# A change to a kernel

A Trainium2 kernel in raw Bass. Each change is traced through the code before it is run; then its result is given, and at the end why.

## The inputs

From the reference program:

~~~python
D_MODEL = 1024
BATCH = 1
SEQ = 512
DEPTH = 1
MIX_WIDTH = D_MODEL
HGRN_WIDTH = MIX_WIDTH // 2
HGRN_HEADS = 4
HGRN_HEAD_DIM = HGRN_WIDTH // HGRN_HEADS
CONV_WIDTH = MIX_WIDTH - HGRN_WIDTH
CONV_GROUPS = 8
CONV_K = 3
FFN_CONV_K = 3
D_FF = 2816
CHUNK = 64
EPS = 1e-6
IN_COLS = 4 * HGRN_WIDTH + 3 * CONV_WIDTH
DEPTH_2 = 2
N_A_LAYERS = DEPTH_2 // 2
N_B_LAYERS = DEPTH_2 - N_A_LAYERS
POOL_WINDOWS = (2, 4, 8, 16)
N_POOL_GROUPS = len(POOL_WINDOWS)
POOL_GROUP = D_MODEL // N_POOL_GROUPS
N_HEADS = 16
QK_NOPE_DIM = 128
QK_ROPE_DIM = 64
QK_DIM = QK_NOPE_DIM + QK_ROPE_DIM
V_DIM = 128
Q_LORA_RANK = 256
KV_LORA_RANK = 128
ROPE_THETA = 10000.0
Q_BLOCK = 128
RMS_EPS = 1e-6
_drawn_inputs = setup_inputs
def setup_inputs(seed=0):
    out = dict(first_inputs(seed))
    for name, value in second_inputs(seed + 1).items():
        if name != "x":
            out[name + "_2"] = value
    return out
def setup_inputs(seed=0):
    import zlib
    import numpy as np
    out = dict(_drawn_inputs(seed))
    spreads = {}
    factors = {'ffn_pre_norm_2': 8.0,
     'mix_norm_2': 6.092,
     'ffn_post_norm_2': 8.0,
     'pool_scale_2': 5.784,
     'kv_in_norm_2': 8.0,
     'ckv_norm_2': 22.654,
     'q_lora_norm_2': 8.0,
     'final_norm_2': 8.042}
    for name, (base, spread) in spreads.items():
        noise = np.random.default_rng([zlib.crc32(name.encode()), seed]).standard_normal(out[name].shape)
        drawn = base * np.exp(spread * noise) if base else spread * noise
        out[name] = __import__('jax').numpy.asarray(drawn.astype(out[name].dtype))
    for name, factor in factors.items():
        out[name] = (out[name] * factor).astype(out[name].dtype)
    return out
~~~

## The kernel

This version passes the check below. Parts that the changes do not touch are left out, as marked.

~~~python
from contextlib import ExitStack
import concourse.bass as bass
from concourse import mybir
F32 = mybir.dt.float32
F32R = mybir.dt.float32r
BF16 = mybir.dt.bfloat16
U8 = mybir.dt.uint8
ACT = mybir.ActivationFunctionType
ALU = mybir.AluOpType
AX_X = mybir.AxisListType.X
P = 128
T = 512
# ... lines 13 to 15 left out
FT = FF // P
TC = T // P
UC = 256
UNIT = DT * UC
# ... lines 20 to 25 left out
RING = 4
LOG_EXP = "natural_log_exp_and_others"
LEVELS = [1, 2, 4, 8, 16, 32, 64]
QUARTERS = 4
# ... lines 30 to 37 left out
    COL[_name] = _at
    _at += _n
NVEC = _at
# ... lines 41 to 47 stand in the diff
    UB[_name], GB[_name] = _u, _g
    _u += _nu
    _g += _ng
UNITS = _u
MB, _m = {}, 0
for _name, _nk in [("w_out", 1), ("down0", 3), ("w_o", 2)]:
# ... lines 54 to 56 left out
CHUNKS = [2, 3, 3, 3]
# ... lines 58 to 60 left out
HT = T // 2
# ... lines 62 to 94 left out
def build(nc, A, out):
    ctx = ExitStack()
    with ctx:
        def sb(name, shape, dt=F32, where=ctx):
            return where.enter_context(nc.sbuf_tensor(name, shape, dt))
        def sem(name):
            return ctx.enter_context(nc.semaphore(name))
# ... lines 102 to 105 left out
        R = sb("R", [P, T])
        acc = sb("acc", [P, T])
        sq = sb("sq", [P, 2 * T])
        work = sb("work", [P, 6 * T])
# ... lines 110 to 115 left out
        perm = sb("perm", [P, P])
# ... lines 117 to 206 left out
        QN = sb("QN", [P, 4 * T], F32, at)
        VV = sb("VV", [P, TC * 512], F32, at)
        QRt = sb("QRt", [P, 2 * T], F32, at)
        Prb = sb("Prb", [P, 10 * P], F32, at)
        rope_q = sb("rope_q", [P, 2 * T], F32, at)
        ckhi = sb("ckhi", [P, T], F32R, at)
        cklo = sb("cklo", [P, T], F32R, at)
        cqhi = sb("cqhi", [P, QR * T], F32R, at)
        cqlo = sb("cqlo", [P, QR * T], F32R, at)
        PT = sb("PT", [P, 10 * P], F32, at)
# ... lines 217 to 222 stand in the diff
        ring, stat, misc = banks[:RING], banks[4], banks[5]
        bank_x, bank_y, bank_d = ([banks[b] for b in pair] for pair in ((0, 3), (1, 5), (2, 6)))
        plain_banks = [[banks[0:2], banks[2:4]], [banks[5:7], [banks[7], banks[4]]]]
        first_down, later_down = (0, 1, 2, 3, 4, 5, 6, 7), (0, 1, 2, 7, 4, 3, 5, 6)
        U_BANKS = (0, 1, 2, 7), (3, 5, 6, 0)
        Z_BANKS = 4, 7, 5, 6
# ... lines 229 to 240 left out
        cols_turned = sem("cols_turned")
        cols_ready = sem("cols_ready")
# ... lines 243 to 248 stand in the diff
        parts_used = sem("parts_used")
        groups_done = sem("groups_done")
        evacuated = sem("evacuated")
# ... lines 252 to 262 left out
        small_log = sem("small_log")
# ... lines 264 to 306 left out
        qrope_part = sem("qrope_part")
# ... lines 308 to 319 left out
        outlo_ready = sem("outlo_ready")
# ... lines 321 to 351 left out
        def tile(t, k, n=T):
            return t[:, k * n:(k + 1) * n] if isinstance(k, int) else t[:, bass.ds(k * n, n)]
# ... lines 354 to 390 left out
        def _(sp):
# ... lines 392 to 394 left out
            for j in range(4):
                sp.dma_start(xtok[:, :, j * UC:(j + 1) * UC], xin[:, :, j * UC:(j + 1) * UC]).then_inc(x_loaded[j], 16)
                sp.dma_start(slot(raw, 0)[:, 2 * j:2 * j + 2, :], win[:, 2 * j:2 * j + 2, 512:512 + UC]
                             ).then_inc(first_part[j] if j < 3 else raw_ready[0], 16)
            def load(n, s, pieces):
                if not (isinstance(n, int) and n < 2):
                    sp.wait_ge(wlo_ready[s], split_count(n, s) - 4)
                for dst, src in pieces[:-1]:
                    sp.dma_start(dst, src).then_inc(part_loaded, 16)
                    parts[0] += 16
                if len(pieces) > 1:
                    sp.wait_ge(part_loaded, parts[0])
                sp.dma_start(*pieces[-1]).then_inc(raw_ready[s], 16)
            parts = [0]
            for j, part in enumerate([1, 0, 5, 6, 4, 3, 2]):
# ... lines 410 to 413 left out
                if j == 0:
                    for name, n in VECTORS:
                        if COL[name]:
                            sp.dma_start(rows[COL[name]:COL[name] + n, 0:P], vector_rows(name)).then_inc(rows_loaded, 16)
                    taps = A["ffn_conv_w"].rearrange("a b (k p) -> (a b k) p", p=P)
                    sp.dma_start(rows[0:88, P:2 * P], taps[0:88]).then_inc(rows_loaded, 16)
                    sp.dma_start(rows[0:44, 2 * P:3 * P], taps[88:132]).then_inc(rows_loaded, 16)
                    for dst, name in ((wide_masks, "masks"), (wide_causal, "causal"), (perm, "perm")):
                        sp.dma_start(dst[:, :], A[name]).then_inc(consts_loaded, 16)
            def column_blocks(name, w, ksplit, unroll=False):
                nk = len(ksplit)
                for i in steps(sp, 2, unroll):
                    for b in range(2):
                        k0 = 0
                        for j, kt in enumerate(ksplit):
                            s = (b * nk + j) % 2
                            c0 = i * (2 * UC) + b * UC
                            src = w[:, k0:k0 + kt, c0:c0 + UC] if isinstance(c0, int) else \
# ... lines 432 to 464 left out
            sp.wait_ge(m7_done, strassen_no(1, FT // 2 - 1, 1) + 1)
            sp.dma_start(inv[:, :], A["inv_count"].to_broadcast([P, 4 * 16])).then_inc(inv_loaded, 16)
# ... lines 467 to 472 left out
            def load_rope_kv():
                sp.wait_ge(down_done, group_no(3, 0, 0))
                sp.dma_start(rope_kv[:, :], A["rope"]).then_inc(rope_kv_loaded, 16)
# ... lines 476 to 483 left out
            def quarter_weights(q):
                def cols_of(t):
                    return t[:, q * 512:(q + 1) * 512] if isinstance(q, int) else t[:, bass.ds(q * 512, 512)]
                def heads(t, e0, e1):
                    return uq[:, t, q * 4:(q + 1) * 4, e0:e1] if isinstance(q, int) else \
                        uq[:, t, bass.ds(q * 4, 4), e0:e1]
                sp.wait_ge(wlo_ready[0], split_count(q * 2 + UB["attn"], 0) - 4)
                if not isinstance(q, int):
                    sp.wait_ge(keys_split, 1)
                sp.dma_start(r0[:, 0:512], cols_of(uk)).then_inc(part_loaded, 16)
                sp.dma_start(r0[:, 512:1024], cols_of(uv)).then_inc(part_loaded, 16)
                sp.dma_start(r0[:, 1024:1536].rearrange("p (h e) -> p h e", h=4),
                             heads(0, 0, NOPE)).then_inc(part_loaded, 16)
                sp.dma_start(r0[:, 1536:2048].rearrange("p (h e) -> p h e", h=4),
                             heads(1, 0, NOPE)).then_inc(raw_ready[0], 16)
                sp.wait_ge(wlo_ready[1], split_count(q * 2 + (UB["attn"] + 1), 1) - 4)
                sp.dma_start(r1[:, 0:256].rearrange("p (h e) -> p h e", h=4),
                             heads(0, NOPE, NOPE + ROPE)).then_inc(rope_part_loaded, 16)
                sp.dma_start(r1[:, 256:512].rearrange("p (h e) -> p h e", h=4),
                             heads(1, NOPE, NOPE + ROPE)).then_inc(raw_ready[1], 16)
            quarter_weights(0)
            sp.wait_ge(down_done, group_no(4, 0, 0))
# ... lines 506 to 511 stand in the diff
            sp.dma_start(g_row[:, :], A["final_norm_2"].rearrange("(o d) -> o d", o=1).to_broadcast([P, D])
                         ).then_inc(g_row_loaded, 16)
            for c in range(TC):
                if c in (0, 2, 3):
                    sp.wait_ge(scaled_vec, (1, 0, 2, 3)[c])
                if c in (1, 3):
                    sp.wait_ge(scaled_act, (0, 1, 0, 2)[c])
                sp.dma_start(out[0, c * P:(c + 1) * P, :], ob[:, c * D:(c + 1) * D]).then_inc(stored, 16)
            sp.wait_ge(stored, 16 * TC)
        @block.gpsimd
        def _(pool):
            nc.gpsimd.memset(ones[:, :], 1.0).then_inc(ones_ready, 1)
            nc.gpsimd.memset(eps[:, :], EPS).then_inc(ones_ready, 1)
            def rope_lo(n):
                pool.wait_ge(whi_ready[1], split_count(n, 1))
                c = slice(UNIT, UNIT + 512)
                nc.gpsimd.tensor_tensor(wlo[:, c], raw[:, c], whi[:, c].bitcast(F32), ALU.subtract
                                        ).then_inc(wlo_ready[1], 4)
            def split_lo(n, s):
                pool.wait_ge(whi_ready[s], split_count(n, s))
                c = slice(s * UNIT, (s + 1) * UNIT)
                nc.gpsimd.tensor_tensor(wlo[:, c], raw[:, c], whi[:, c].bitcast(F32), ALU.subtract
                                        ).then_inc(wlo_ready[s], 4)
            def sum_squares(name, splits=()):
# ... lines 536 to 538 left out
                for k in range(1, ADDS[name] + 1):
                    if k == 4 and splits:
                        split_lo(splits[0], 1)
# ... lines 542 to 545 left out
                    nc.gpsimd.tensor_tensor(acc[:, :], a0, tile(sq, k % 2), ALU.add).then_inc(acc_added, 1)
            def unit_sums(m, i, h):
# ... lines 548 to 553 left out
                nc.gpsimd.tensor_tensor(s1, a21, a22, ALU.add).then_inc(adds_done[h], 1)
# ... lines 555 to 559 left out
            def ffn_sums(m):
                for pos in range(4):
                    n = 4 * (m - 1) + pos
                    t, last = t_sums[pos % 2], t_last[:, pos * HT:(pos + 1) * HT]
# ... lines 564 to 573 left out
                    nc.gpsimd.tensor_tensor(last, w[2], t[:, HT:2 * HT], ALU.subtract).then_inc(tsum_added, 1)
# ... lines 575 to 598 left out
            with pool.Fori(0, FT // 2) as i:
                split_lo(i * 2 + (UB["up0"] + 3), 1)
# ... lines 601 to 606 left out
            nc.gpsimd.tensor_tensor(at_ident, at_ident, ident[:, :], ALU.add).then_inc(span_added, 1)
            for w in range(4):
                pool.wait_ge(span_added, 2 + w)
                nc.gpsimd.tensor_tensor(span(w + 1)[:, 16:SPAN], span(w)[:, 16:SPAN],
                                        span(w)[:, 16 - (1 << w):SPAN - (1 << w)], ALU.add).then_inc(span_added, 1)
# ... lines 612 to 614 left out
            sum_squares("kv_pre1")
            ffn_sums(3)
            sum_squares("mix1")
# ... lines 618 to 625 stand in the diff
        @block.scalar
        def _(a):
            nc.scalar.preload_act_table_set(LOG_EXP)
            a.dma_start(ident[:, :], A["ident"]).then_inc(ident_loaded, 16)
            a.dma_start(rows[0:DT, 0:P], vector_rows(VECTORS[0][0])).then_inc(first_row_loaded, 16)
            def split_hi(n, s, signal=None, value=None):
                a.wait_ge(raw_ready[s], (n - s) * 8 + 16)
                if signal is not None:
                    a.wait_ge(signal, value)
                nc.scalar.activation(whi[:, s * UNIT:(s + 1) * UNIT], raw[:, s * UNIT:(s + 1) * UNIT],
                                     ACT.Copy).then_inc(whi_ready[s], 4)
            def half_hi(n, s, part, signal, value):
                a.wait_ge(raw_ready[s], (n - s) * 8 + 16)
                a.wait_ge(signal, value)
                c = slice(part * P, (part + 1) * P)
                nc.scalar.activation(slot(whi, s)[:, :, c], slot(raw, s)[:, :, c], ACT.Copy).then_inc(whi_ready[s], 2)
# ... lines 642 to 651 left out
            def xg_hi(signal, value, t, gain, k, w=None, dst=None):
                a.wait_ge(signal, value)
                nc.scalar.activation(tile(xghi if dst is None else dst, k), tile(t, k), ACT.Copy,
                                     scale=1.0 if gain is None else col(gain, k if w is None else w)
                                     ).then_inc(xghi_ready, 1)
            def first_weights(p):
# ... lines 658 to 661 left out
                c = slice(p * 512, (p + 1) * 512)
# ... lines 663 to 675 left out
            for p in (2, 3):
                c = slice(p * UNIT // 2, (p + 1) * UNIT // 2)
# ... lines 678 to 681 left out
            split_hi(2, 0, groups_done, GB["w_in"] + 2)
            def root(name, dst=None, sums=None):
                j = NORM[name]
                dst, sums = R[:, :] if dst is None else dst, stat[:, :] if sums is None else sums
                a.wait_ge(sums_ready, j + 1)
                nc.scalar.activation(dst, sums, ACT.Ln, bias=eps[:, :], scale=1.0 / D).then_inc(rstd_log, 1)
                a.wait_ge(rstd_log, j + 1)
                nc.scalar.activation(dst, dst, ACT.Exp, scale=-0.5).then_inc(rstd_ready, 1)
            smalls = [0]
            def root_of(t, sums, n, signal, value):
                smalls[0] += 1
                a.wait_ge(signal, value)
                nc.scalar.activation(t, sums, ACT.Ln, bias=eps[:, :], scale=1.0 / n).then_inc(small_log, 1)
                a.wait_ge(small_log, smalls[0])
# ... lines 696 to 741 left out
            def project(name, ksplit, norm, unroll=False, t=xT, limit=UNITS, after=None, seam=False):
                nk = len(ksplit)
                nc.scalar.preload_act_table_set(LOG_EXP)
                for i in steps(a, 2, unroll):
                    for b in range(2):
# ... lines 747 to 758 left out
                        for f in range(2):
# ... lines 760 to 766 left out
                            if seam:
                                a.wait_ge(groups_done, k + (GB[name] + 1))
                                src = ring[gr][:, :]
                            else:
                                a.wait_ge(evacuated, k + (GB[name] + 1))
                                src = tile(t, k)
                            nc.scalar.activation(tile(sq, f), src, ACT.Square).then_inc(square_ready, 1)
# ... lines 774 to 784 left out
            def up(m, norm=None, conv=False):
                name = f"up{m}"
                gb, hb = GB[name], FT * m
                def step(i, first):
# ... lines 789 to 795 left out
                    for f in range(2):
                        if conv:
                            a.wait_ge(evacuated, i * 4 + (gb + f + 1))
                            nc.scalar.activation(tile(Tt, f), tile(Ut, f), ACT.Copy,
                                                 scale=tap_col(i, 2, 0, f)).then_inc(tap_ready, 1)
                    for f in range(2):
                        if conv:
                            a.wait_ge(conv_ready, i * 4 + (f + 1))
                        else:
                            a.wait_ge(evacuated, i * 4 + (gb + f + 1))
                        nc.scalar.activation(tile(Tt, f), tile(Tt, f), ACT.Silu).then_inc(silu_ready, 1)
                    for f in range(2):
                        if conv:
                            a.wait_ge(evacuated, i * 4 + (gb + f + 3))
# ... lines 810 to 835 left out
            def fill_down(m, c, b):
# ... lines 837 to 842 left out
                dst = sxhi[b // 2][:, 0:w] if s else whi[:, (b // 2) * UNIT:(b // 2) * UNIT + w]
                nc.scalar.activation(dst, raw[:, s * UNIT:s * UNIT + w], ACT.Copy).then_inc(whi_ready[s], 4)
# ... lines 845 to 854 left out
            def keep(m, i, h, which):
                u = strassen_no(m, i, h)
                done, kept_, src, at_ = {
# ... lines 858 to 862 left out
                nc.scalar.activation(kept[h][:, at_ * HT:(at_ + 1) * HT], src, ACT.Copy).then_inc(kept_, 1)
# ... lines 864 to 953 left out
            def plain_tail(name, norm, gain, off=0, dst=None):
                def tail(m):
                    split_hi(UB[name], 0, down_done, group_no(m, 3, 4))
                    for k in range(DT):
                        xg_hi(down_taken, group_no(m, 3, k + 1), xT, gain, k, k + off, dst)
                        square(norm, k, xT)
                    split_hi(UB[name] + 1, 1, down_done, group_no(m, 3, 8))
# ... lines 961 to 970 left out
            for u in range(2):
# ... lines 972 to 975 left out
                split_hi(UB["pool"] + u + 2, u, u_done, 4 * (u + 1))
# ... lines 977 to 984 left out
            ffn(2, "post0", plain_tail("kv", "kv_pre1", "kv_in_norm_2", dst=xghi_kv), down_done, group_no(1, 3, 8))
            split_hi(UB["kv"] + 2, 0, groups_done, GB["kv"] + 2)
# ... lines 987 to 991 left out
            split_hi(UB["kv"] + 3, 1, groups_done, GB["kv"] + 4)
# ... lines 993 to 1000 left out
            def rope_hi(n, q, value):
                a.wait_ge(raw_ready[1], (n - 1) * 8 + 16)
                a.wait_ge(rope_part_loaded, q * 16 + 16)
                a.wait_ge(groups_done, value)
                c = slice(UNIT, UNIT + 512)
                nc.scalar.activation(whi[:, c], raw[:, c], ACT.Copy).then_inc(whi_ready[1], 4)
            def query_hi(j):
# ... lines 1008 to 1013 stand in the diff
            nc.scalar.activation(ckhi[:, :], Ut[:, 0:T], ACT.Copy).then_inc(latent_hi, 1)
            keys_hi(UB["attn"], 0, 1024, UNIT, 2)
            query_hi(0)
            rope_hi(UB["attn"] + 1, 0, GB["dq"] + 4)
            query_hi(1)
# ... lines 1019 to 1029 stand in the diff
                        e = 4 * h + i
                        a.wait_ge(negmax_ready, q * 16 + (e + 1))
                        c = 4 * (h % 2) + i
# ... lines 1033 to 1037 left out
                for h in range(4):
# ... lines 1039 to 1047 left out
                    a.wait_ge(turned_ready, q * 12 + (3 * h + 3))
                    nc.scalar.activation(PT[:, 7 * P:10 * P], banks[6][:, 0:3 * P], ACT.Copy).then_inc(turned_act, 1)
                    if h < 2:
# ... lines 1051 to 1056 stand in the diff
            def after_block(b):
                if b == 2:
                    return
                for pos in ((0,), (1,), (), (2, 3))[b]:
                    if pos > 1:
                        a.wait_ge(groups_done, GB["w_o"] + 8)
                    plain_act(4, pos)
            project("w_o", [8, 8], "post1", unroll=True, after=after_block)
# ... lines 1065 to 1068 left out
            ffn(4, "post1", last_tail, groups_done, GB["w_o"] + 8)
# ... lines 1070 to 1072 left out
            for c, d in ((1, slice(D, 2 * D)), (3, slice(3 * D + D // 2, 4 * D))):
                nc.scalar.activation(ob[:, d], ob[:, d], ACT.Copy, scale=rcol[:, c:c + 1]).then_inc(scaled_act, 1)
        @block.tensor
        def _(pe):
            def unit_ready(n, s):
                pe.wait_ge(wlo_ready[s], split_count(n, s))
            def product(bank, w, wl, x, xl, first, last):
                nc.tensor.matmul(bank, wl, x, start=first, stop=False, skip_group_check=True)
                nc.tensor.matmul(bank, w, xl, start=False, stop=False, skip_group_check=True)
                return nc.tensor.matmul(bank, w, x, start=False, stop=last, skip_group_check=True)
            def three(bank, whi_, wlo_, xhi, xlo, first, last):
                nc.tensor.matmul(bank, wlo_, xhi, start=first, stop=False)
                nc.tensor.matmul(bank, whi_, xlo, start=False, stop=False)
                return nc.tensor.matmul(bank, whi_, xhi, start=False, stop=last)
# ... lines 1087 to 1125 left out
            def up_unit(n, s, g, xg, order=range(DT)):
                unit_ready(n, s)
                w, wl = slot(whi, s), slot(wlo, s)
                for f in range(2):
                    bank_free(g + f)
                    bank = ring[(2 * s + f) % RING][:, :]
# ... lines 1132 to 1287 left out
            def old_ffn(m, norm):
# ... lines 1289 to 1291 left out
                for f in range(2):
                    pe.wait_ge(wlo_ready[0], split_count(n, 0) - 2 + 2 * f)
                    bank_free(GB[name] + 4 + f)
                    for k in range(DT):
                        last = three(ring[f][:, :], slot(whi, 0)[:, k, f * P:(f + 1) * P],
                                     slot(wlo, 0)[:, k, f * P:(f + 1) * P], tile(xghi, k), tile(xglo, k),
                                     k == 0, k == DT - 1)
                    last.then_inc(groups_done, 1)
# ... lines 1300 to 1360 left out
            def plain_pairs(m, order, between, cut_at):
                for pos, h, d in order:
                    if pos == 0 and d == 0:
# ... lines 1364 to 1367 left out
                        if h:
                            pe.wait_ge(evacuated, GB[{1: "pool", 2: "kv", 3: "dq", 4: "x_out"}[m]])
# ... lines 1370 to 1380 left out
            def turn_rows(k):
                bank = banks[turn_banks[k]]
# ... lines 1383 to 1411 left out
            def down_chunk(m, c):
                kt = 2 * CHUNKS[c]
                last = PAIR0[c] + CHUNKS[c] - 1
                def group(g, ks):
                    b, f = g // 2, g % 2
                    n, s = down_no(m, c, b), b % 2
                    if ks[0] == 0:
                        pe.wait_ge(wlo_ready[s], split_count(n, s))
                        pe.wait_ge(out_taken, 2 * unit_no(m, last, int(g > 4)) + 2 if c else
                                   2 * unit_no(m, int(g > 3), int(g in (2, 3, 4, 7))) + 2)
                        if group_no(m, c, g) >= 8:
                            pe.wait_ge(down_taken, group_no(m, c, g) - 7)
                    o = (b // 2) * UNIT
                    for k in ks:
                        pe.wait_ge(pair_ready, pair_no(m, PAIR0[c] + k // 2) + 1)
                        at_ = slice(k * UC + f * P, k * UC + (f + 1) * P)
                        if s:
                            left, left_lo = sxhi[b // 2][:, at_], sxlo[b // 2][:, at_]
                        else:
                            left, left_lo = whi[:, o + at_.start:o + at_.stop], wlo[:, o + at_.start:o + at_.stop]
                        ins = three(banks[(later_down if c else first_down)[g]][:, :], left, left_lo, tile(chi, k), tile(clo, k),
                                    k == 0, k == kt - 1)
                    if ks[-1] == kt - 1:
                        ins.then_inc(down_done, 1)
# ... lines 1436 to 1444 left out
            def ffn(m, order, between, cut_at=(3, 1, 1)):
                pe.wait_ge(evacuated, GB[{1: "pool", 2: "kv", 3: "dq", 4: "x_out"}[m]] - (0, 0, 0, 4, 2)[m])
# ... lines 1447 to 1459 left out
            for w in range(4):
# ... lines 1461 to 1465 left out
                for c in range(TC):
# ... lines 1467 to 1470 left out
                    bank = banks[U_BANKS[u][c]][:, half * UC:(half + 1) * UC]
# ... lines 1472 to 1487 left out
            for k in range(DT):
                w, bank = k // 2, banks[Z_BANKS[k % 4]]
# ... lines 1490 to 1494 left out
                for c in range(TC):
                    left = mixed_u[:, c * D + k * P:c * D + (k + 1) * P]
                    n = min(P + 16, T - c * P)
                    if c == 0:
                        nc.tensor.matmul(bank[:, 0:16], left, bands[:, w * SPAN:w * SPAN + 16],
                                         start=True, stop=False, skip_group_check=True)
                        nc.tensor.matmul(bank[:, 16:n], left, bands[:, w * SPAN + 32:w * SPAN + 16 + n],
                                         start=False, stop=False, skip_group_check=True)
                    else:
                        m = nc.tensor.matmul(bank[:, c * P:c * P + n], left, bands[:, w * SPAN + 16:w * SPAN + 16 + n],
# ... lines 1505 to 1507 left out
            def narrow(name, norm, counts, bank0):
                for u in range(2):
                    unit_ready(UB[name] + u, u)
                    bank_free(GB[name] + u)
                    w, wl = slot(whi, u, DT, P), slot(wlo, u, DT, P)
                    for k in range(DT):
                        pe.wait_ge(xg_ready, XG[name] + k + 1)
                        m = three(ring[bank0 + u][:, :], w[:, k, :], wl[:, k, :], tile(xghi_kv if name == "kv" else xghi, k),
# ... lines 1516 to 1521 left out
            def key_extras():
# ... lines 1523 to 1525 left out
                nc.tensor.matmul(banks[7][:, :], perm[:, :], Ut[:, T:2 * T], start=True, stop=True
# ... lines 1527 to 1529 left out
            w0 = whi[:, 0:UNIT], wlo[:, 0:UNIT]
            w1 = whi[:, UNIT:2 * UNIT], wlo[:, UNIT:2 * UNIT]
            gb = GB["attn"]
            def keys(x):
                c = slice(x * P, (x + 1) * P)
                three(banks[x][:, :], w0[0][:, c], w0[1][:, c], ckhi[:, :], cklo[:, :], True, True
# ... lines 1536 to 1544 left out
            nc.tensor.matmul(banks[7][:, :], ones[:, :], PT[:, T:2 * T], start=False, stop=True
                             ).then_inc(query_sums, 1)
            pe.wait_ge(rstd_log, NORM["mix1"] + 1)
# ... lines 1548 to 1554 stand in the diff
                    for kt in range(QR):
                        o = 1024 + kt * 512 + x * P
# ... lines 1557 to 1597 stand in the diff
                        nc.tensor.matmul(ring[i][:, 0:n], QN[:, h * T + i * P:h * T + (i + 1) * P],
                                         KN[:, h * T:h * T + n], start=True, stop=False)
                        r = (h // 2) * T + i * P
                        nc.tensor.matmul(ring[i][:, 0:n], QRt[:, r:r + P], Tt[:, (h % 2) * T:(h % 2) * T + n],
# ... lines 1602 to 1604 left out
                def next_keys(h):
                    if last:
                        return
                    if h == 2:
                        unit_ready(q * 2 + (UB["attn"] + 2), 0)
# ... lines 1610 to 1612 left out
                        keys(x)
                scores(0)
                for h in range(4):
# ... lines 1616 to 1622 stand in the diff
                        for j in range(i + 1):
                            bank, at_ = [(banks[4], i), (banks[5], i - 1), (banks[6], i - 2), (banks[6], 2)][j]
                            m = nc.tensor.transpose(bank[:, at_ * P:(at_ + 1) * P],
# ... lines 1626 to 1632 left out
                    pe.wait_ge(outlo_ready, q * 4 + (h + 1))
                    seg = 0
                    for j in range(TC):
                        if j == (1 if h == 3 else 0):
                            pe.wait_ge(turned_vec, q * 4 + (h + 1))
                        elif j < 3:
                            pe.wait_ge(turned_act, q * 8 + (2 * h + (2 if j == 2 else 1)))
                        n = (TC - j) * P
                        m = nc.tensor.matmul(banks[7][:, j * P:T], VV[:, j * 512 + h * P:j * 512 + (h + 1) * P],
# ... lines 1642 to 1644 left out
            with pe.Fori(0, QUARTERS - 1) as q:
                attend(q)
            attend(QUARTERS - 1)
            project("w_o", [8, 8], oThi, oTlo, outlo_ready, 1)
# ... lines 1649 to 1655 left out
        def _(v):
            def split_lo(n, s):
                v.wait_ge(whi_ready[s], split_count(n, s))
                c = slice(s * UNIT, (s + 1) * UNIT)
                nc.vector.tensor_tensor(wlo[:, c], raw[:, c], whi[:, c].bitcast(F32), ALU.subtract
                                        ).then_inc(wlo_ready[s], 4)
# ... lines 1662 to 1715 left out
            def take(l, g):
                v.wait_ge(evacuated, g)
                for h in range(HH):
                    v.wait_ge(groups_done, g + 1)
                    nc.vector.copy_predicated(
                        SD[:, h * TC * P:(h + 1) * TC * P].rearrange("p (c t) -> p c t", c=TC),
                        mask[:, l:l + 1, :].to_broadcast([P, TC, P]),
                        ring[g % RING][:, :].rearrange("p (c t) -> p c t", c=TC)).then_inc(evacuated, 1)
                    g += 1
                return g
# ... lines 1726 to 1839 left out
            def half_lo(n, s, part):
                v.wait_ge(whi_ready[s], split_count(n, s) - 2 + 2 * part)
                c = slice(part * P, (part + 1) * P)
                nc.vector.tensor_tensor(slot(wlo, s)[:, :, c], slot(raw, s)[:, :, c],
                                        slot(whi, s)[:, :, c].bitcast(F32), ALU.subtract).then_inc(wlo_ready[s], 2)
# ... lines 1845 to 1882 left out
            def add_normed(y, first, xg, next_gain):
# ... lines 1884 to 1886 left out
                for k in range(DT):
                    v.wait_ge(resid_part, first + k + 1)
                    nc.vector.tensor_tensor(tile(xT, k), tile(xT, k), tile(y, k), ALU.add).then_inc(resid_ready, 1)
# ... lines 1890 to 1899 left out
            def up(m, norm=None, conv=False):
                name = f"up{m}"
                gb, hb = GB[name], FT * m
                def step(i, first):
                    def conv_rest(f, half, dst):
# ... lines 1905 to 1907 left out
                        for tap, sh, signal in ((1, 1, conv_part), (0, 2, conv_ready)):
                            if sh == 2:
                                v.wait_ge(conv_part, i * 4 + (n + 1))
                            nc.vector.scalar_tensor_tensor(dst[:, sh:T], u[:, 0:T - sh], tap_col(i, tap, half, f),
                                                           dst[:, sh:T], ALU.mult, ALU.add).then_inc(signal, 1)
# ... lines 1913 to 1915 left out
                    for f in range(2):
                        v.wait_ge(groups_done, i * 4 + (gb + f + 1))
# ... lines 1918 to 1928 left out
                    for f in range(2):
                        v.wait_ge(groups_done, i * 4 + (gb + f + 3))
                        nc.vector.tensor_tensor(tile(Ut if conv else At, f), ring[2 + f][:, :], R[:, :], ALU.mult
                                                ).then_inc(evacuated, 1)
                    for f in range(2):
# ... lines 1934 to 1936 left out
                        else:
                            v.wait_ge(evacuated, i * 4 + (gb + f + 3))
# ... lines 1939 to 1985 left out
            def take_unit(m, i, h):
# ... lines 1987 to 1991 left out
                nc.vector.tensor_tensor(t[:, 0:T], bank_x[h][:, :], kept[h][:, 0:T], ALU.add).then_inc(out_taken, 1)
                v.wait_ge(m7_done, u + 1)
                v.wait_ge(m4_kept, u + 1)
                nc.vector.tensor_tensor(halves(t[:, T:2 * T]), rep_halves(bank_y[h][:, 0:HT]),
                                        halves(kept[h][:, T:2 * T]), ALU.add).then_inc(out_taken, 1)
# ... lines 1997 to 2024 left out
            def take_down(m, c, g):
# ... lines 2026 to 2029 left out
                nc.vector.scalar_tensor_tensor(tile(xT, g), banks[(later_down if c else first_down)[g]][:, :], 0.5, tile(xT, g),
                                               ALU.mult, ALU.add).then_inc(down_taken, 1)
# ... lines 2032 to 2114 left out
            def add_y(k):
                v.wait_ge(resid_part, DT + k + 1)
                nc.vector.tensor_tensor(tile(xT, k), tile(xT, k), ytile(k), ALU.add).then_inc(resid_ready, 1)
# ... lines 2118 to 2155 left out
            def add_mixed(k):
                v.wait_ge(z_done, k + 1)
                nc.vector.scalar_tensor_tensor(tile(xT, k), banks[Z_BANKS[k % 4]][:, :], col("pool_scale_2", k),
                                               tile(xT, k), ALU.mult, ALU.add).then_inc(mixed_ready, 1)
# ... lines 2160 to 2170 left out
            split_lo(UB["kv"] + 2, 0)
# ... lines 2172 to 2184 left out
            split_lo(UB["kv"] + 3, 1)
# ... lines 2186 to 2191 left out
            nc.vector.tensor_tensor(krope, krope, k0, ALU.add).then_inc(ck_ready, 1)
# ... lines 2193 to 2197 left out
            nc.vector.memset(Tt[0:64, T:2 * T], 0.0).then_inc(outlo_ready, 1)
# ... lines 2199 to 2201 left out
            def latent_lo(j):
                v.wait_ge(latent_hi, j + 1)
                if j == 0:
                    nc.vector.tensor_tensor(cklo[:, :], Ut[:, 0:T], ckhi[:, :].bitcast(F32), ALU.subtract
# ... lines 2206 to 2212 left out
            for u in range(2):
# ... lines 2214 to 2217 left out
                if u == 0:
                    latent_lo(0)
                    v.wait_ge(whi_ready[0], split_count(UB["attn"], 0) - 2)
# ... lines 2221 to 2224 left out
            for s, n, c in ((0, UB["attn"], slice(1024, UNIT)), (1, UB["attn"] + 1, slice(UNIT, UNIT + 512))):
                v.wait_ge(whi_ready[s], split_count(n, s))
                nc.vector.tensor_tensor(wlo[:, c], raw[:, c], whi[:, c].bitcast(F32), ALU.subtract
                                        ).then_inc(wlo_ready[s], 4)
# ... lines 2229 to 2266 stand in the diff
                        v.wait_ge(scores_ready, q * 16 + (e + 1))
                        nc.vector.tensor_reduce(rowmax[:, c:c + 1], ring[i][:, 0:(i + 1) * P], AX_X, ALU.max
# ... lines 2269 to 2284 left out
                for h in range(4):
# ... lines 2286 to 2295 left out
                    if h < 3:
                        normalise(h + 1)
# ... lines 2298 to 2307 stand in the diff
            def after_block(b):
                for pos in ((0,), (1,), (), (2, 3))[b]:
                    plain_vec(4, pos)
            project("w_o", [8, 8], xT, 1.0, unroll=True, after=after_block)
            def last_tail(m):
                def take_rows(k):
                    f = slice(k * P, (k + 1) * P)
# ... lines 2315 to 2336 left out
            for c, d in ((0, slice(0, D)), (2, slice(2 * D, 3 * D)), (3, slice(3 * D, 3 * D + D // 2))):
                nc.vector.tensor_scalar(ob[:, d], ob[:, d], rcol[:, c:c + 1], None, ALU.mult).then_inc(scaled_vec, 1)
def constants():
# ... lines 2340 to 2344 left out
    perm = np.zeros((P, P), np.float32)
    for m in range(P):
        if m % ROPE < ROPE // 2:
            perm[m + ROPE // 2, m] = -1.0
        else:
            perm[m - ROPE // 2, m] = 1.0
# ... lines 2351 to 2354 left out
    return {
        "ident": np.eye(P, dtype=np.float32), "perm": perm,
# ... lines 2357 to 2383 left out
~~~

## The check

Each version is built for the chip and then run in the instruction-level simulator with its race detector on. The run must end, and the outputs must be finite and agree with the reference within bounds. A version can fail by a data race, a semaphore race, a deadlock, NaN or inf, wrong values, a read of memory that it has not written, or a refusal by the build. The simulator fills memory that was never written with NaN and refuses most reads of bytes that still belong to an earlier tile. The race detector takes semaphore waits and drains, with what follows from them, as order. Queue order serves between TensorE's matmuls and transposes, except in the row-tile case below; on another engine it does not order a compute instruction's write after an earlier compute instruction's read, whatever the distance. It also counts as data races, when nothing orders them, two engines on one PSUM bank and 32-partition quadrant, reads included; two matmuls from different row tiles of one tiling mode into one bank and quadrant; and two Pool instructions in which different Q7 cores both read or both write the same 16 partitions, the cores being counted from each operand's start partition. A wait on an engine's compute instruction covers its earlier compute instructions. Most reads of SBUF or PSUM bytes last written under another tensor's name are refused, padding included.

## Change 1, to the kernel above

~~~diff
--- before.py
+++ after.py
@@ -41,7 +41,7 @@
 PHASES = [("x_in", 0, 8), ("w_in", 14, 64), ("cross", 0, 8), ("state_out", 0, 4), ("w_out", 4, 8),
           ("up0", 22, 44), ("down0", 12, 8),
           ("ffn1", 38, 0), ("pool", 2, 0), ("ffn2", 38, 0), ("kv", 2, 4), ("ffn3", 38, 0), ("dq", 2, 4),
-          ("attn", 8, 64), ("w_o", 8, 8), ("ffn4", 38, 0), ("x_out", 0, 8)]
+          ("attn", 8, 56), ("w_o", 8, 8), ("ffn4", 38, 0), ("x_out", 0, 8)]
 UB, GB = {}, {}
 _u = _g = 0
 for _name, _nu, _ng in PHASES:
@@ -217,6 +217,7 @@
         at.close()
         kept = [kept0[:, :], sq[:, :]]
         QRr = Prb[:, 0:2 * T]
+        QRs = work[:, 2 * T:4 * T]
         def probs(h):
             return work[:, 2 * T:2 * T + 10 * P] if h % 2 == 0 else Prb[:, :]
         banks = [ctx.enter_context(nc.psum_tensor(f"bank{b}", [P, 512], F32)) for b in range(8)]
@@ -243,6 +244,8 @@
         part_loaded = sem("part_loaded")
         rope_part_loaded = sem("rope_part_loaded")
         keys_split = sem("keys_split")
+        qrope_turned = sem("qrope_turned")
+        sin_signed = sem("sin_signed")
         raw_ready = [sem("raw_ready0"), sem("raw_ready1")]
         whi_ready = [sem("whi_ready0"), sem("whi_ready1")]
         wlo_ready = [sem("wlo_ready0"), sem("wlo_ready1")]
@@ -506,6 +509,7 @@
             sp.dma_start(rope_q[:, :], A["rope"]).then_inc(rope_q_loaded, 16)
             with sp.Fori(1, QUARTERS) as q:
                 quarter_weights(q)
+            sp.wait_ge(qrope_turned, QUARTERS * 32)
             column_blocks("w_o", kp(A["w_o_2"][0]), [8, 8])
             ffn(4)
             sp.wait_ge(m7_done, strassen_no(4, FT // 2 - 1, 1) + 1)
@@ -618,8 +622,6 @@
             with pool.Fori(0, QUARTERS - 1) as q:
                 rope_lo(q * 2 + (UB["attn"] + 3))
                 split_lo(q * 2 + (UB["attn"] + 2), 0)
-            split_lo(UB["w_o"] + 1, 1)
-            split_lo(UB["w_o"], 0)
             sum_squares("post1")
             ffn_sums(4)
             sum_squares("final")
@@ -1008,6 +1010,11 @@
                 a.wait_ge(evacuated, GB["dq"] + (1, 4)[j])
                 nc.scalar.activation(tile(cqhi, j), tile(At, j), ACT.Copy, scale=col("q_lora_norm_2", j)
                                      ).then_inc(latent_hi, 1)
+            def turn_queries(q):
+                a.wait_ge(evacuated, q * 14 + (GB["attn"] + 6))
+                src, dst = (t.rearrange("(a w p) c -> a w p c", w=2, p=32) for t in (QRr, QRs))
+                for b in range(2):
+                    nc.scalar.dma_start(dst[:, 1 - b], src[:, b]).then_inc(qrope_turned, 16)
             a.wait_ge(groups_done, GB["dq"] + 1)
             keys_hi(UB["attn"], 0, 0, 1024, 2)
             a.wait_ge(latent_ready, 1)
@@ -1019,11 +1026,11 @@
             root_of(R[:, :], banks[7][:, :], QR * P, query_sums, 1)
             def attend(q):
                 if isinstance(q, int):
-                    split_hi(UB["w_o"] + 1, 1, groups_done, q * 16 + (GB["attn"] + 10))
-                    split_hi(UB["w_o"], 0, groups_done, q * 16 + (GB["attn"] + 16))
+                    turn_queries(q)
                 else:
-                    rope_hi(q * 2 + (UB["attn"] + 3), q + 1, q * 16 + (GB["attn"] + 10))
-                    a.wait_ge(groups_done, q * 16 + (GB["attn"] + 16))
+                    turn_queries(q)
+                    rope_hi(q * 2 + (UB["attn"] + 3), q + 1, q * 14 + (GB["attn"] + 6))
+                    a.wait_ge(groups_done, q * 14 + (GB["attn"] + 14))
                     keys_hi(q * 2 + (UB["attn"] + 2), q + 1, 0, UNIT, 4)
                 def exps(h, i0=0, i1=TC):
                     for i in range(i0, i1):
@@ -1051,6 +1058,10 @@
                         exps(h + 1, TC - 1)
                     a.wait_ge(out_ready, q * 4 + (h + 1))
                     nc.scalar.activation(tile(oThi, q * 4 + h), banks[7][:, :], ACT.Copy).then_inc(outhi_ready, 1)
+                    if isinstance(q, int) and h < 2:
+                        half_hi(UB["w_o"], 0, h, groups_done, q * 14 + (GB["attn"] + 14))
+                    elif isinstance(q, int) and h == 3:
+                        split_hi(UB["w_o"] + 1, 1)
             with a.Fori(0, QUARTERS - 1) as q:
                 attend(q)
             attend(QUARTERS - 1)
@@ -1548,7 +1559,11 @@
             def attend(q):
                 last = isinstance(q, int)
                 def group(n):
-                    pe.wait_ge(evacuated, q * 16 + (gb + n - 7))
+                    if n == 7:
+                        pe.wait_ge(small_log, 7)
+                        pe.wait_ge(outlo_ready, q * 4 + 1)
+                    if n > 7:
+                        pe.wait_ge(evacuated, q * 14 + (gb + n - 7))
                     return banks[n % 8][:, :]
                 def queries(x, n):
                     bank = group(n)
@@ -1557,41 +1572,31 @@
                         m = three(bank, w0[0][:, o:o + P], w0[1][:, o:o + P],
                                   tile(cqhi, kt), tile(cqlo, kt), kt == 0, kt == QR - 1)
                     m.then_inc(groups_done, 1)
-                for x in range(4):
-                    c = slice(x * P, (x + 1) * P)
-                    if x == 3:
-                        pe.wait_ge(small_log, 7)
-                        pe.wait_ge(outlo_ready, q * 4 + 1)
-                    three(banks[4 + x][:, :], ckhi[:, c], cklo[:, c], w0[0][:, 512:1024], w0[1][:, 512:1024],
-                          True, True).then_inc(groups_done, 1)
-                unit_ready(q * 2 + UB["attn"], 0)
                 unit_ready(q * 2 + (UB["attn"] + 1), 1)
                 pe.wait_ge(latent_split, 1 + QR)
                 for j in range(2):
-                    bank = group(8 + j)
+                    bank = group(4 + j)
                     for kt in range(QR):
                         o = kt * 256 + j * P
                         m = three(bank, w1[0][:, o:o + P], w1[1][:, o:o + P],
                                   tile(cqhi, kt), tile(cqlo, kt), kt == 0, kt == QR - 1)
                     m.then_inc(groups_done, 1)
-                queries(0, 10)
-                queries(1, 11)
-                for j in range(2):
-                    bank = group(12 + j)
-                    pe.wait_ge(evacuated, q * 16 + (gb + 9 + j))
-                    nc.tensor.matmul(bank, perm[:, :], tile(QRr, j), start=True, stop=True
-                                     ).then_inc(groups_done, 1)
-                queries(2, 14)
-                queries(3, 15)
+                unit_ready(q * 2 + UB["attn"], 0)
+                for x in range(4):
+                    c = slice(x * P, (x + 1) * P)
+                    three(group(6 + x), ckhi[:, c], cklo[:, c], w0[0][:, 512:1024], w0[1][:, 512:1024],
+                          True, True).then_inc(groups_done, 1)
+                for x in range(4):
+                    queries(x, 10 + x)
                 def scores(h, i0=0, i1=TC):
                     if h % 2 == 0:
                         pe.wait_ge(qrope_ready, q * 2 + (h // 2 + 1))
                     for i in range(i0, i1):
                         if i == i0:
-                            pe.wait_ge(evacuated, q * 16 + (gb + (11, 12, 15, 16)[h]))
+                            pe.wait_ge(evacuated, q * 14 + (gb + 11 + h))
                         if h == 0:
                             if i == 3:
-                                pe.wait_ge(evacuated, q * 16 + (gb + 12))
+                                pe.wait_ge(evacuated, q * 14 + (gb + 12))
                         else:
                             pe.wait_ge(exp_ready, q * 16 + (4 * (h - 1) + i + 1))
                         n = (i + 1) * P
@@ -1616,7 +1621,7 @@
                     if h < 3:
                         scores(h + 1, 0, TC - 1 if h < 2 else TC)
                     if h == 0:
-                        pe.wait_ge(evacuated, q * 16 + (gb + 16))
+                        pe.wait_ge(evacuated, q * 14 + (gb + 14))
                     for i in range(TC):
                         pe.wait_ge(probs_ready, q * 16 + (4 * h + i + 1))
                         off = i * (i + 1) // 2
@@ -2229,38 +2234,46 @@
             scale = float((NOPE + ROPE) ** -0.5)
             v.wait_ge(rope_q_loaded, 16)
             gb = GB["attn"]
+            for b in (0, 2):
+                minus = rope_q[b * 32:b * 32 + 32, T:2 * T]
+                nc.vector.tensor_scalar(minus, minus, -1.0, None, ALU.mult).then_inc(sin_signed, 1)
             def take_keys(q, x):
-                v.wait_ge(groups_done, q * 16 + (gb + x + 1))
+                v.wait_ge(groups_done, q * 14 + (gb + x + 1))
                 nc.vector.tensor_copy(tile(KN, x), banks[x][:, :]).then_inc(evacuated, 1)
             for x in range(4):
                 take_keys(0, x)
             def attend(q):
                 last = isinstance(q, int)
                 def take(n, dst):
-                    v.wait_ge(groups_done, q * 16 + (gb + n + 1))
+                    v.wait_ge(groups_done, q * 14 + (gb + n + 1))
                     nc.vector.tensor_tensor(dst, banks[n % 8][:, :], R[:, :], ALU.mult).then_inc(evacuated, 1)
-                for n in range(4, 8):
-                    v.wait_ge(groups_done, q * 16 + (gb + n + 1))
-                    nc.vector.tensor_copy(tile(VV, n % 4), banks[n][:, :]).then_inc(evacuated, 1)
+                def take_values(n):
+                    v.wait_ge(groups_done, q * 14 + (gb + n + 1))
+                    nc.vector.tensor_copy(tile(VV, n - 6), banks[n % 8][:, :]).then_inc(evacuated, 1)
                 v.wait_ge(small_root, 7)
                 for j in range(2):
-                    take(8 + j, tile(QRr, j))
+                    take(4 + j, tile(QRr, j))
+                take_values(6)
+                take_values(7)
                 for j in range(2):
-                    v.wait_ge(evacuated, q * 16 + (gb + 9 + j))
+                    v.wait_ge(evacuated, q * 14 + (gb + 5 + j))
                     nc.vector.tensor_tensor(tile(QRt, j), tile(QRr, j), rope_q[:, 0:T], ALU.mult
                                             ).then_inc(qrope_part, 1)
+                take_values(8)
+                take_values(9)
                 for j in range(2):
                     take(10 + j, tile(QN, j))
+                v.wait_ge(qrope_turned, q * 32 + 32)
+                v.wait_ge(sin_signed, 2)
                 for j in range(2):
-                    v.wait_ge(groups_done, q * 16 + (gb + 13 + j))
-                    v.wait_ge(qrope_part, q * 2 + (j + 1))
-                    nc.vector.tensor_tensor(tile(QRr, j), banks[4 + j][:, :], rope_q[:, T:2 * T], ALU.mult
-                                            ).then_inc(evacuated, 1)
-                    v.wait_ge(evacuated, q * 16 + (gb + 13 + j))
-                    nc.vector.tensor_tensor(tile(QRt, j), tile(QRt, j), tile(QRr, j), ALU.add
+                    nc.vector.tensor_tensor(tile(QRs, j), tile(QRs, j), rope_q[:, T:2 * T], ALU.mult
+                                            ).then_inc(qrope_part, 1)
+                for j in range(2):
+                    v.wait_ge(qrope_part, q * 4 + (j + 3))
+                    nc.vector.tensor_tensor(tile(QRt, j), tile(QRt, j), tile(QRs, j), ALU.add
                                             ).then_inc(qrope_ready, 1)
                 for j in range(2):
-                    take(14 + j, tile(QN, 2 + j))
+                    take(12 + j, tile(QN, 2 + j))
                 def maxes(h, i0=0, i1=TC):
                     for i in range(i0, i1):
                         e, c = 4 * h + i, 4 * (h % 2) + i
@@ -2298,10 +2311,16 @@
                     if h > 1 and not last:
                         for x in (0, 1) if h == 2 else (2, 3):
                             take_keys(q + 1, x)
+                    if last and h == 2:
+                        half_lo(UB["w_o"], 0, 1)
                     v.wait_ge(outhi_ready, q * 4 + (h + 1))
                     nc.vector.tensor_tensor(tile(oTlo, q * 4 + h), banks[7][:, :],
                                             tile(oThi, q * 4 + h).bitcast(F32), ALU.subtract
                                             ).then_inc(outlo_ready, 1)
+                    if last and h == 1:
+                        half_lo(UB["w_o"], 0, 0)
+                    elif last and h == 3:
+                        split_lo(UB["w_o"] + 1, 1)
             with v.Fori(0, QUARTERS - 1) as q:
                 attend(q)
             attend(QUARTERS - 1)
~~~

### Trace

1. The diff, hunk by hunk.
- PHASES: "attn" groups 64 to 56, so 14 per quarter; GB of "w_o" and later shifts by 8.
- `QRs = work[:, 2*T:4*T]`, an alias of the bytes that `probs(0)` and `probs(2)` use (`work[:, 2T : 2T+10P]`).
- New semaphores `qrope_turned`, `sin_signed`.
- SP: `wait_ge(qrope_turned, QUARTERS * 32)` before the w_o column blocks.
- Pool: the two w_o `split_lo` calls go.
- ScalarE: `turn_queries` issues two DMAs, QRr to QRs; w_o splits move into the head loop as `half_hi` and `split_hi`.
- TensorE: `group` renumbered; rope groups 4,5, values 6 to 9, queries 10 to 13; perm matmuls removed.
- VectorE: sign flip of sine rows; new take order; rotation through QRs; w_o low halves.

2. Group numbering per quarter, gb=GB["attn"]: keys 0-3 in banks 0-3, rope 4,5 in banks 4,5, values 6,7,8,9 in banks 6,7,0,1, queries 10-13 in banks 2,3,4,5. VectorE evacuates 0-3 keys, 4,5 rope, 6,7,8,9 values, 10,11, then 12,13. Evacuated counts 14 a quarter, in group order. That agrees with `evacuated, q*14 + gb + n - 7`: group n needs group n-8 evacuated, i.e. count gb+n-7. For n=8: gb+1, key 0. For n=13: gb+6, rope 5. It closes.

3. Groups 4-6 have no evacuation wait. Do banks 4, 5 and 6 hold older readers? In the previous quarter banks 4-6 carry the turned probabilities, read by VectorE (`turned_vec`) and ScalarE (`turned_act`). The printed matmuls of h=3 wait `turned_vec, q*4+(h+1)` and `turned_act, q*8+(2*h+2)` before the output product, so TensorE has waited for all those reads. In the first quarter, before the change, banks 4-6 were written first by values x=0..2, behind the `rstd_log, NORM["mix1"] + 1` wait printed before `attend`; now by rope into 4,5 and values into 6. The same three banks precede the `n == 7` waits. The rope groups additionally come after `latent_split`. Bank 7 still has `small_log, 7` and `outlo_ready, q*4+1`. The latter: memset of Tt gives 1, and quarter q-1's last output gives q*4+1, so bank 7 is released.

4. Is the stationary data ready? Values read w0 columns 512:1024. Previously values ran before `unit_ready(...,0)`, so only the first half was needed; now they follow the full `unit_ready`. Rope reads w1 with `unit_ready(...,1)` and the latents by `latent_split`, 1+QR. ckhi and cklo are covered by that or by the keys' earlier use. Good.

5. Weights released. `rope_hi` for q+1 overwrites whi slot 1 after groups_done q*14+gb+6, which is groups 4,5 done: w1 is read only by them. `keys_hi` for q+1 waits gb+14, all groups including queries 13, the last reader of w0. The wlo halves: Pool's `split_lo(q*2+UB+2,0)` waits whi_ready[0], whose increment follows gb+14. The SP load overwrites raw on wlo_ready; no dependence on groups. Closed.

6. groups_done wait for keys q+1: `take_keys(q+1, x)` waits (q+1)*14+gb+x+1; `next_keys` produces those four after the 14 of quarter q. Total 3*14+14=56 matches PHASES. For evacuated: in h=2,3 take_keys add 4 towards the next quarter, consistent.

7. Does `scores` wait rightly? Head h needs QN tile h: evacuated count gb+10+h+1 = gb+11+h, which matches. The banks: scores(0) write ring[0..3]; ring 0,1 carried values 8,9 (evacuated by gb+10), ring 2 query 10 (gb+11), ring 3 query 11 (gb+12). `i == 3` waits gb+12. For i=0..2 the count gb+11 covers banks 0,1,2. Good. The turns write banks 4,5,6 at h=0 after `gb+14`, so queries 12,13 in banks 4,5 are taken. Banks 6,7 taken long before.

8. QRr and Prb. QRr = Prb[:, 0:2T]; it is written by takes 4,5 in quarter q+1. Probs(1), probs(3) of quarter q were in Prb; they are written by ScalarE or VectorE and read by TensorE transposes. Before VectorE's take 4 of q+1 it waits groups_done for group 4 of q+1, which TensorE does after all its quarter q work. So the WAR with transposes closes. Later, Prb for h=1 gets written while the DMA read of QRr must have completed: VectorE waits `qrope_turned, q*32+32` before producing qrope_ready, on which scores rest, and exps rest on scores. Closed. The QRt product reads QRr on VectorE before; exps(1) by ScalarE come after negmax_ready from VectorE, after those reads.

9. QRs = work[2T:4T] is written by DMA in quarter q. Prior use: probs(2) of quarter q-1 in work, read by TensorE transposes at h=2. The ScalarE queue issues the DMA after `evacuated, q*14+gb+6`. That is after group 5 of quarter q is done, so after TensorE's h=3 of q-1. Closed. The work[2T:..] use before quarter 0: work lies among VectorE and ScalarE users (dq, norm phases), partly left out; the old `probs(0)` first write to work came a little later, after scores. Could an earlier user of work still be live at the first DMA? The lines are left out. The DMA waits on evacuated gb+6, i.e. VectorE's sixth attn evacuation, covering earlier VectorE work, and through it TensorE's group 5, which waits on `latent_split` and unit_ready. `root_of(R...)` precedes on ScalarE. Not decidable beyond that, and no printed line conflicts.

10. QRs writes and reads on VectorE. `tensor_tensor(QRs j, QRs j, sin)` after qrope_turned full; then `qrope_part` increments. Per quarter qrope_part: 2 from the cosine product plus 2 here = 4. The wait is `q*4 + (j+3)`: j=0 gives third, the first sine product; j=1 fourth. The cosine parts 1,2 are covered. Good. Then probs(0) overwrites QRs: exps wait on negmax, itself after scores, which wait on qrope_ready; j=1's reads of QRs 3T:4T: scores(0) waits only `qrope_ready, q*2+1`, yet maxes(0) follow on VectorE's queue both adds, and negmax covers earlier VectorE instructions. Closed.

11. The rotation. perm: out[m] = sum_k perm[k,m] x[k]; for m%64<32, out = -x[m+32]; else x[m-32]. The DMA: `(a w p) c -> a w p c` with w=2,p=32: dst[:,1-b] from src[:,b], a partition swap of 32-blocks: QRs[m]=QRr[m±32]. The sign is put on rope_q sine rows for blocks b=0 and 2: partitions 0-31 and 64-95, those with m%64<32. The sign agrees. The negation needs `rope_q_loaded, 16`, which precedes. Start partitions 0 and 64, 32 partitions. In-place on VectorE, fine.

12. Are the DMA access patterns legal? `dst[:, 1-b]` has shape [2 (a), 32 (p), 1024 (c)]: dim 0 steps 64 partitions with count 2, dim 1 steps whole partitions with count 32. The Trainium skill's page on DMA engines says an SBUF-side access pattern "whose non-leading dim steps whole partitions" builds and runs but mis-addresses: the DGE takes the partition from dim 0 only and applies later steps inside that partition's row. Do the dims merge? a has step 64 rows and count 2, p step 1 row and count 32; 64 is not 32, so they cannot merge into one partition dim. So the pattern stays a, p, c, with a second partition-stepping dim on both sides.

13. What then does this version meet? On the chip the data would land in unrelated bytes: p-steps of a whole row run along the same partition, past the tensor. QRr and QRs would then be touched only on partitions 0 and 64 (b=0 source) or 32 and 96. Does the build refuse it? The page says neuron-cc rejects only the plain transposed form, and that the rest builds. Does the simulator model it flat or as the chip? If flat, the rotation is right and values agree. If as the chip, p-steps of a row leave QRs partitions unwritten and reads run beyond Prb into other tensors, an access out of bounds or other tensors' bytes, or a refusal by a builder check. The printed lines cannot say which.

14. Does other passing code use such an SBUF pattern? The `r0[...].rearrange("p (h e) -> p h e")` loads keep partitions in dim 0, and broadcast loads likewise. None printed steps partitions in a later dim. So nothing supports it.

15. The w_o splits. `half_hi(UB["w_o"],0,h,...)` waits raw_ready[0] and gb+14+q*14, w0's last use. q=3: 42+gb+14 = gb+56. It writes columns of slot 0 by part, inc 2 each; `half_lo` on VectorE waits split_count-2+2*part, incs 2 each: total 4, same as `split_lo`. `split_hi(UB["w_o"]+1,1)` has no signal: slot 1 whi was last read by groups 4,5 of q=3, and ScalarE's gb+14 wait earlier covers it. Its raw load: SP waits `qrope_turned, 128` then wlo_ready. SP's new wait comes before w_o loads; ScalarE's DMAs for q=3 do not depend on them. VectorE at h=1 `half_lo` after oTlo; ScalarE half_hi at h=0 needs only groups and raw. No cycle. Pool's removal: Pool's next `sum_squares("post1")` is independent.

16. qrope_turned sharing: 32 per quarter from two DMAs; wait q*32+32, and q+1's DMAs are issued after evacuated of group 5 in q+1, after VectorE's wait in q. No early fill.

17. Weighing. All counts, banks and overlaps close. The one fault found is the DMA pattern of `turn_queries`, two partition-stepping dims, which the skill calls mis-addressed without an error. Under that account the reads and writes leave the tensors' rows: QRr's p-steps run past Prb, and most of QRs's rows keep stale or unwritten bytes. The run past the rows would first show as a read of another tensor's bytes or as an access out of bounds; a flat-indexing simulator would pass it instead. A builder refusal is also open. The forecast leans to the refusal of the operand by the build, since the pattern breaks a rule the hardware imposes and is fixed at build time.

Verdict before the run: the build refuses it (chance of passing: 42 in 100).

### Result

The version was refused by the build.

~~~text
AssertionError: Cannot rearrange SBTensorHandle or PSumTensorHandle across different partitions
  line 1066, in _: attend(q)
  line 1031, in attend: turn_queries(q)
  line 1015, in turn_queries: src, dst = (t.rearrange("(a w p) c -> a w p c", w=2, p=32) for t in (QRr, QRs))
  line 1015, in <genexpr>: src, dst = (t.rearrange("(a w p) c -> a w p c", w=2, p=32) for t in (QRr, QRs))
~~~

## Trying a fix

Step 12 found it: the refused `rearrange("(a w p) c -> a w p c", w=2, p=32)` on `QRr` and `QRs` puts partitions in a second dimension. A repair needs four copies of 32 consecutive partitions each, so `qrope_turned` gains 64 a quarter and both its waits must follow.

~~~diff
--- before.py
+++ after.py
@@ -510,5 +510,5 @@
             with sp.Fori(1, QUARTERS) as q:
                 quarter_weights(q)
-            sp.wait_ge(qrope_turned, QUARTERS * 32)
+            sp.wait_ge(qrope_turned, QUARTERS * 64)
             column_blocks("w_o", kp(A["w_o_2"][0]), [8, 8])
             ffn(4)
@@ -1013,7 +1013,7 @@
             def turn_queries(q):
                 a.wait_ge(evacuated, q * 14 + (GB["attn"] + 6))
-                src, dst = (t.rearrange("(a w p) c -> a w p c", w=2, p=32) for t in (QRr, QRs))
-                for b in range(2):
-                    nc.scalar.dma_start(dst[:, 1 - b], src[:, b]).then_inc(qrope_turned, 16)
+                for b in range(4):
+                    o = (b ^ 1) * 32
+                    nc.scalar.dma_start(QRs[o:o + 32, :], QRr[b * 32:b * 32 + 32, :]).then_inc(qrope_turned, 16)
             a.wait_ge(groups_done, GB["dq"] + 1)
             keys_hi(UB["attn"], 0, 0, 1024, 2)
@@ -2264,5 +2264,5 @@
                 for j in range(2):
                     take(10 + j, tile(QN, j))
-                v.wait_ge(qrope_turned, q * 32 + 32)
+                v.wait_ge(qrope_turned, q * 64 + 64)
                 v.wait_ge(sin_signed, 2)
                 for j in range(2):
~~~

Each copy now has one run of partitions in its leading dimension, and blocks 0 and 1, and 2 and 3, change places, which is the swap that `perm` made. Both waits take the full count, 64 a quarter and 256 in all. The new risk is a fault hidden by the refusal: an earlier user of `work` in left-out lines, or the moved `w_o` splits. The printed orders close, so a pass is likelier than not. Chance of passing: 74 in 100.

The patched version passed the check.

The run confirms the cause: the four copies build, and both waits at 64 a quarter pass with the new group numbering; the patched version was not run on a chip. The patch cures the fault for the check and keeps the whole change, the removal of the `perm` matmuls included. It gives up only the pair of transfers, now four a quarter. No run tested a hunk alone.

## Why change 1 failed

The rule is the builder's, and the message states it: in raw Bass a `rearrange` of an SBUF or PSUM tensor handle may not split its partition dimension. It is raised while the pattern is formed, so neither DMA is reached. Before the change no pattern did this: the blocks were swapped by a TensorE matmul with `perm`, whose operands keep all 128 partitions in dim 0.

On a chip. The build refuses this version, so no program exists and nothing reaches a chip.

The trace in hindsight. Step 12 came nearest: a steps 64 partitions with count 2, p steps 1 with count 32, so they cannot merge. It found the operands, though the refusal falls on the `rearrange` call itself, before the slices `dst[:, 1 - b]` and `src[:, b]` that follow it.

Step 13 left a refusal, an access out of bounds and a pass in a flat simulator open; the message settles on refusal. Step 17's choice of refusal was a lean rather than a deduction, since the skill page it rests on speaks of patterns that build. Step 9 left the earlier users of `work` undecided because their lines are left out; the patched version keeps QRs there and passed.

To carry over. When a change in raw Bass rearranges an SBUF tensor, check whether the pattern splits its partition dim; the builder refuses that, and here the partition blocks are reached by slicing dim 0, one DMA for each block.
